# A change to a kernel

A Trainium2 kernel in raw Bass. Each change is traced through the code before it is run; then its result is given, and at the end why.

## The inputs

From the reference program:

~~~python
D_MODEL = 1024
BATCH = 1
SEQ = 256
DEPTH = 2
HEAD_DIM = 64
S5_WIDTH = D_MODEL // 4
S5_GROUP = 16
S5_GROUPS = S5_WIDTH // S5_GROUP
S5_STATE = 64
MOBA_WIDTH = 3 * D_MODEL // 8
MOBA_HEADS = MOBA_WIDTH // HEAD_DIM
GDN_WIDTH = 3 * D_MODEL // 8
GDN_HEADS = GDN_WIDTH // HEAD_DIM
MIX_WIDTH = S5_WIDTH + MOBA_WIDTH + GDN_WIDTH
IN_SIZES = (S5_WIDTH, MOBA_WIDTH, MOBA_WIDTH, MOBA_WIDTH,
            GDN_WIDTH, GDN_WIDTH, GDN_WIDTH, GDN_WIDTH, GDN_HEADS, GDN_HEADS)
IN_COLS = sum(IN_SIZES)
MOBA_BLOCK = 256
MOBA_TOPK = 3
MOBA_QBLOCK = 32
GDN_CHUNK = 64
CONV_WIDTH = 4
D_FF = 7 * D_MODEL // 2
N_EXPERTS = 8
TOP_K = 2
N_DENSE = (DEPTH + 1) // 2
N_MOE = DEPTH // 2
DEEPNORM_ALPHA = (2 * DEPTH) ** 0.25
DEEPNORM_BETA = (8 * DEPTH) ** -0.25
LN_EPS = 1e-5
RMS_EPS = 1e-6
kernel_name = "hymba_s5_moba_gdn_deepnorm_moe"
F32 = jnp.float32
~~~

The reference program's inputs, by name, type and shape:

~~~text
x: float32 [1, 256, 1024]
w_in: float32 [2, 1024, 2956]
w_out: float32 [2, 1024, 1024]
s5_lam_re: float32 [2, 16, 64]
s5_lam_im: float32 [2, 16, 64]
s5_log_dt: float32 [2, 16]
s5_b_re: float32 [2, 16, 64, 16]
s5_b_im: float32 [2, 16, 64, 16]
s5_c_re: float32 [2, 16, 16, 64]
s5_c_im: float32 [2, 16, 16, 64]
s5_d: float32 [2, 16, 16]
s5_glu_w: float32 [2, 256, 256]
s5_glu_b: float32 [2, 256]
gdn_conv_w: float32 [2, 4, 1152]
gdn_a_log: float32 [2, 6]
gdn_dt_bias: float32 [2, 6]
gdn_norm_w: float32 [2, 64]
ln1_g: float32 [2, 1024]
ln1_b: float32 [2, 1024]
ln2_g: float32 [2, 1024]
ln2_b: float32 [2, 1024]
ffn_w_gate: float32 [1, 1024, 3584]
ffn_w_up: float32 [1, 1024, 3584]
ffn_w_down: float32 [1, 3584, 1024]
moe_router: float32 [1, 1024, 8]
moe_w_gate: float32 [1, 8, 1024, 3584]
moe_w_up: float32 [1, 8, 1024, 3584]
moe_w_down: float32 [1, 8, 3584, 1024]
~~~

## The kernel

This version passes the check below. Parts that the changes do not touch are left out, as marked.

~~~python
from contextlib import ExitStack
import numpy as np
import concourse.bass as bass
from concourse import mybir
ALU = mybir.AluOpType
ACT = mybir.ActivationFunctionType
F32 = mybir.dt.float32
F32R = mybir.dt.float32r
I32 = mybir.dt.int32
U32 = mybir.dt.uint32
AX_X = mybir.AxisListType.X
P = 128
D = 1024
T = 256
L = 2
NB = T // P
# ... lines 17 to 23 left out
FF = 3584
FC = FF // 512
# ... lines 26 to 42 left out
for _j in range(1, FC):
    SEQ += [(w, _j, p) for w in "GU" for p in range(2)] + [("D", _j - 1, p) for p in range(2)]
SEQ += [("D", FC - 1, p) for p in range(2)]
# ... lines 46 to 48 left out
ROUND = SEQ[4:NP - 2] + [(w, FC, p) for w in "GU" for p in range(2)] + SEQ[NP - 2:]
# ... lines 50 to 52 left out
_names = ["ident", "cum", "ncum", "same", "ch0", "ch1", "ones", "causal", "before", "iota"]
_halves = ["idc", "cumc", "neguc", "lv0", "lv1", "lv2", "lv3", "lv4", "lv5", "nidc"]
# ... lines 55 to 61 stand in the diff
    same = (a // CH) == (b // CH)
    c = np.zeros((P, CW), np.float32)
# ... lines 64 to 68 left out
    put("ncum", np.where((a <= b) & same, -1.0, 0.0))
# ... lines 70 to 72 left out
    put("ones", 1.0)
    put("causal", np.where(b <= a, 0.0, NEG))
    pos, col = a % CH, r[None, :CH]
    put("idc", pos == col)
    put("nidc", np.where(pos == col, -1.0, 0.0))
    put("cumc", pos <= col)
    put("neguc", np.where(pos <= col, 0.0, NEG))
    for v in range(6):
        s = 1 << v
        put(f"lv{v}", ((col // s) % 2 == 1) & (pos // s == col // s - 1))
# ... lines 83 to 88 stand in the diff
for _n, _w in (("lre", L * ST), ("lim", L * ST), ("ldt", L * ST), ("d", L * 2), ("gb", L * 2), ("conv", L * 36),
               ("alog", L * NH), ("dtb", L * NH), ("nw", L * HD), ("c", L * ST * 32), ("router", KT * NE)):
    PO[_n] = PW
# ... lines 92 to 99 left out
A_HI = A_XS + 2 * D * NB
A_LO = A_HI + PARTS * PIECE
A_HT = A_LO + PARTS * PIECE
A_SG = A_HT + 4096
A_H = A_SG + 1024
# ... lines 105 to 109 left out
O_SQ, O_RN, O_TG = 512, 2816, 512
O_Y, O_SIG = 11264, 12032
# ... lines 112 to 118 stand in the diff
            return ctx.enter_context(nc.sbuf_tensor(name, [P, cols], dt))
        sems = {}
        def sem(name):
            sems[name] = ctx.enter_context(nc.semaphore(name))
            return sems[name]
        arena = sb("arena", ARENA)
# ... lines 125 to 127 left out
        x = sb("x", NB * D)[:, :].rearrange("p (b d) -> p b d", b=NB)
        xT = arena[:, A_XT:A_XT + KT * T].rearrange("p (k t) -> p k t", k=KT)
        cst = sb("cst", CW)
        par = sb("par", PW)
        score_rows = sb("score_rows", NH * 3 * P)
        lnrow = score_rows[:, 0:2 * D].rearrange("p (g d) -> p g d", g=2)
        phase = arena[:, A_PHASE:A_PHASE + 2 * ST * T]
# ... lines 135 to 141 stand in the diff
            return cst[rows, CO[name]:CO[name] + (CH if name in _halves else P)]
        ident = C("ident")
# ... lines 144 to 195 left out
        S = zf(O_ST, 384).rearrange("p (j e) -> p j e", j=3)
# ... lines 197 to 205 left out
        xg_in = arena[:, A_HT + 3072:A_HT + 3072 + D]
        pick = score_rows[:, 2 * D:2 * D + T].rearrange("p (b s) -> p b s", b=2)
# ... lines 208 to 211 left out
        sg = arena[:, A_SG:A_SG + 1024]
        hh = arena[:, A_H:A_H + 1024]
# ... lines 214 to 220 left out
        nA = sm(244, 12)
# ... lines 222 to 228 left out
        hi_ready, lo_ready, piece_used = sem("hi_ready"), sem("lo_ready"), sem("piece_used")
# ... lines 230 to 235 left out
        x_ready, xt_psum, xt_act, xt_dve = (sem(n) for n in ("x_ready", "xt_psum", "xt_act", "xt_dve"))
        proj_psum, proj_evac = sem("proj_psum"), sem("proj_evac")
        s5_step, s5_reduced, s5_sines = sem("s5_step"), sem("s5_reduced"), sem("s5_sines")
# ... lines 239 to 248 left out
        nrm_psum, nrm_ln, nrm_ready, qk_ready = (sem(n) for n in ("nrm_psum", "nrm_ln", "nrm_ready", "qk_ready"))
        conv_v, z_silu = sem("conv_v"), sem("z_silu")
# ... lines 251 to 257 stand in the diff
        kk_psum, la_ready, m_ready = sem("kk_psum"), sem("la_ready"), sem("m_ready")
        u_ready, t_psum, t_ready = sem("u_ready"), sem("t_psum"), sem("t_ready")
# ... lines 260 to 265 left out
        ot_psum, mix_ready = sem("ot_psum"), sem("mix_ready")
        res_psum, ln_var, ln_std = sem("res_psum"), sem("ln_var"), sem("ln_std")
# ... lines 268 to 286 stand in the diff
        def by_block(q, l=0):
            return ps[:, q if l else (4, 3, 0, 1)[q], :].rearrange("p (k t) -> p k t", k=4)
        AFTER_H = [AT["G", 1, 0]] + [AT["D", j - 1, 0] for j in range(1, FC)]
# ... lines 290 to 303 left out
        def in_chunk(l, c):
            c0, n = WIN[c]
            return w_in[l].rearrange("(k p) n -> p k n", p=P)[:, :, c0:c0 + n], KT * n
# ... lines 307 to 324 left out
        def _(sp):
            def load_mixer(l):
                for c in range(8):
                    if c >= SLOTS:
                        sp.wait_ge(proj_psum, 13 * l + ((2, 4, 6, 8), (3, 5, 6, 8))[l][c - SLOTS])
                    elif l and c < 3:
                        sp.wait_ge(lo_ready, (NP - 4, NP - 2, NP)[c])
                    elif l:
                        sp.wait_ge(piece_used, AT["U", FC - 1, 1] + 1)
                    if l == 0 and c == 0:
                        first, rest = slice(0, 2 * P), slice(2 * P, 4 * P)
                        sp.dma_start(slot_wide(0)[:, :, first], in_chunk(0, 0)[0][:, :, first]).then_inc(half_loaded, 16)
# ... lines 337 to 339 left out
                    dst, src = (slot_wide(c % SLOTS, WIN[c][1]), in_chunk(l, c)[0]) if c < 6 else \
                        (slot_tall(c % SLOTS), tall(w_out[l], c - 6))
                    sp.dma_start(dst, src).then_inc(slot_loaded[c % SLOTS], 16)
            def first_pieces(l, *w):
                for r in range(RAWS):
                    if r < 4:
                        sp.wait_ge(proj_psum, 13 * l + (10, 10, 13, 13)[r])
                    elif r < 6:
                        sp.wait_ge(wo_used, l + 1)
                    else:
                        sp.wait_ge(res_psum, 4 * (l + 1))
                    sp.dma_start(tiles_of(raw[r], SEQ[r][0]), piece(*w, r)).then_inc(raw_loaded[r], 16)
            def expert_weights(e):
                return [w[0, bass.ds(e, 1)].rearrange("one a b -> (one a) b") for w in (mg, mu, md)]
            def next_piece(r, *w):
                if r != RAWS + 1:
                    sp.wait_ge(lo_ready, r - RAWS + 1 + (r == RAWS))
                sp.dma_start(tiles_of(raw[r % RAWS], SEQ[r][0]), piece(*w, r)).then_inc(raw_loaded[r % RAWS], 16)
            def expert_piece(i, r, own, following):
                w, j, p = (OPENING + ROUND)[r] if r < NP + R0 else ROUND[r - NP - R0]
                later = r >= NP + R0 or j == FC
                if r != RAWS + 1:
# ... lines 362 to 371 stand in the diff
                    own, following = expert_weights(i - first), expert_weights(i - (first - 1))
                    for r in range(RAWS, NP + RAWS):
                        expert_piece(i, r, own, following)
                        if r == TOKENS_AT:
                            tokens_of(i + 1, i + 1)
                last, own = first + NE - 1, expert_weights(NE - 1)
                for r in range(RAWS, NP):
                    sp.wait_ge(lo_ready, at(last, NP, r - RAWS + 1))
                    w = LAST[r - R0][0]
                    sp.dma_start(tiles_of(raw[r % RAWS], w), piece(*own, LAST[r - R0])).then_inc(raw_loaded[r % RAWS], 16)
                    if r == TOKENS_AT:
                        tokens_of(last + 1, last + 1)
            sp.dma_start(x[:, 0, :], x_in[0, 0:P, :]).then_inc(x_loaded[0], 16)
            sp.dma_start(ident, consts[:, 0:P]).then_inc(ident_loaded, 16)
            sp.dma_start(x[:, 1, :], x_in[0, P:T, :]).then_inc(x_loaded[1], 16)
            load_mixer(0)
            dense = (wg[0], wu[0], wd[0])
            tables = [(rows, n) for rows in (xg_rows, y_rows) for n in range(ROWS // P)]
            first_pieces(0, *dense)
            for r in range(RAWS, NP):
                next_piece(r, *dense)
                if r - RAWS < len(tables):
                    rows, n = tables[r - RAWS]
                    last = r - RAWS == len(tables) - 1
# ... lines 396 to 403 stand in the diff
            with sp.If(most > P):
                for r in range(RAWS):
                    sp.wait_ge(lo_ready, at(NE, NP, r - RAWS + 1))
                    w = (OPENING + ROUND)[r][0]
                    sp.dma_start(tiles_of(raw[r], w), piece(*expert_weights(0), (OPENING + ROUND)[r]))\
                        .then_inc(raw_loaded[r], 16)
                stream(NE)
            sp.wait_ge(out_ready, 1)
            sp.dma_start(out[0, 0:P, :], x[:, 0, :]).then_inc(out_stored, 16)
            for c in range(2):
                own = slice(512 * c, 512 * (c + 1))
                sp.wait_ge(out_ready, 2 + c)
                sp.dma_start(out[0, P:T, own], x[:, 1, own]).then_inc(out_stored, 16)
            sp.wait_ge(out_stored, 16 * 3)
# ... lines 418 to 454 left out
        def _(pool):
            step = Order(pool, pool_step)
            pool.dma_start(cst[:, C_REV:CW], consts[:, C_REV:CW]).then_inc(tail_loaded, 16)
            pool.dma_start(par[:, :], params).then_inc(par_loaded, 16)
            pool.wait_ge(slot_loaded[0], 16)
            pool.dma_start(cst[:, P:C_REV], consts[:, P:C_REV]).then_inc(cst_loaded, 16)
            pool.dma_start(b_mat, s5_b[0]).then_inc(b_loaded, 16)
            pool.dma_start(gw, glu_w[0]).then_inc(glu_loaded, 16)
            for l in range(L):
                if l:
                    pool.wait_ge(piece_used, NP)
                    pool.dma_start(b_mat, s5_b[1]).then_inc(b_loaded, 16)
                    pool.dma_start(gw, glu_w[1]).then_inc(glu_loaded, 16)
                pool.wait_ge(pt_psum, NH * (l + 1))
                pool.dma_start(lnrow, ln[2 * l].partition_broadcast(P)).then_inc(ln_loaded, 16)
                for g in range(3):
                    pool.wait_ge(la_ready, 3 * l + g + 1)
                    ij = slice(4 * g, 4 * g + 4)
                    ins = pool.tensor_tensor(M[1][:, ij, :], LA[:, ij, 1, :],
                                             C("lv1").unsqueeze(1).to_broadcast([P, 4, CH]), ALU.mult)
# ... lines 475 to 477 left out
                for v in range(2, 6):
# ... lines 479 to 483 left out
                    pool.tensor_tensor(M[v % 2], LA[:, :, 1, :],
                                       C(f"lv{v}").unsqueeze(1).to_broadcast([P, 12, CH]), ALU.mult)\
                        .then_inc(m_ready, 1)
                pool.wait_ge(x_ready, 2 * NB * l + NB)
                if l == 0:
                    pool.wait_ge(s5_params, 1)
# ... lines 490 to 497 stand in the diff
                                            x[:, b, :], None).then_inc(x_scattered, 16)
            pool.wait_ge(xt_psum, 16)
            pool.wait_ge(x_scattered, 64)
            pool.tensor_scalar(x, x, ALPHA, None, ALU.mult).then_inc(x_scaled, 1)
            pool.wait_ge(y_stored, 16 * NE)
            for b in range(NB):
                for k in range(2):
# ... lines 505 to 511 stand in the diff
                    pool.indirect_dma_start(y_in2[:, b, k, :], None, y_rows,
                                            bass.IndirectOffsetOnAxis(ap=row_of[:, 4 + 2 * k + b:5 + 2 * k + b], axis=0))\
# ... lines 514 to 517 left out
        def _(act):
            af = nc.scalar.activation
            step = Order(act, act_step)
            def high_part(i, r):
                act.wait_ge(raw_loaded[r % RAWS], at(i, 16 * NP // RAWS, 16 * (r // RAWS + 1)))
                if i is not None or r >= PARTS:
                    act.wait_ge(piece_used, at(i, NP, r - PARTS + 1))
                af(hi[r % PARTS][:, :], raw[r % RAWS], ACT.Copy).then_inc(hi_ready, 1)
            def tokens_high(n):
                act.wait_ge(xg_psum, n)
                af(xg[0][:, :], ps[:, 2:4, :].rearrange("p a n -> p (a n)"), ACT.Copy).then_inc(xg_hi, 1)
            def channel_mixer():
                for r in range(NP):
# ... lines 531 to 533 left out
                    if (w, p) == ("G", 1):
                        act.wait_ge(piece_used, r + 1)
                        if j:
                            act.wait_ge(h_ready, j)
                        af(sg[:, :], ps[:, 4:6, :].rearrange("p a n -> p (a n)"), ACT.Silu).then_inc(gate_silu, 1)
# ... lines 539 to 544 left out
            def expert(i, entries, r0, more, combined=False):
                def turned(j):
                    act.wait_ge(ht_psum, at(i, FC, j + 1))
                    af(hT_e[turned_in(j)][0][:, :], ps[:, 6, :], ACT.Copy).then_inc(ht_hi, 1)
                for r, (w, j, p) in enumerate(entries, r0):
                    if (w, j, p) == ("U", FC - 1, 1):
                        act.wait_ge(piece_used, at(i, NP, r + 1))
# ... lines 552 to 554 left out
                    if (w, p) == ("G", 1):
                        act.wait_ge(piece_used, at(i, NP, r + 1))
                        act.wait_ge(h_ready, at(i, FC, j))
                        af(sg[:, 0:512], ps[:, 4, :], ACT.Silu).then_inc(gate_silu, 1)
# ... lines 559 to 563 left out
                if combined:
                    for c in range(2):
                        if c == 0:
                            act.wait_ge(down_part, i + 4)
                        else:
                            act.wait_ge(piece_used, at(i, NP, r0 + len(entries)))
                        af(last_y[0][:, 512 * c:512 * (c + 1)], ps[:, c, :], ACT.Copy).then_inc(last_hi, 1)
                act.wait_ge(y_stored, i * 16 + 16)
                for c in range(2):
# ... lines 573 to 576 left out
                    else:
                        act.wait_ge(piece_used, at(i, NP, r0 + len(entries)))
                    af(ye[:, 512 * c:512 * (c + 1)], ps[:, c, :], ACT.Copy).then_inc(ye_ready, 1)
                act.wait_ge(ye_ready, i * 2 + 2)
                rows = y_rows[i * P:(i + 1) * P, :] if isinstance(i, int) else y_rows[bass.ds(i * P, P), :]
# ... lines 582 to 591 left out
            for l in range(L):
                n_x = 2 * l
                for q in range(2 if l == 0 else 0):
                    act.wait_ge(xt_psum, q + 1)
                    af(xT[:, 2 * q:2 * q + 2, :], ps[:, q, :], ACT.Copy).then_inc(xt_act, 1)
# ... lines 597 to 603 stand in the diff
                    af(s5s[:, 48:64], s5s[:, 80:96], ACT.Sin, bias=cst[:, C_HPI:C_HPI + 1], scale=-1.0)\
                        .then_inc(s5_sines, 1)
# ... lines 606 to 613 left out
                if l:
                    act.wait_ge(x_ready, 4)
# ... lines 616 to 643 left out
                af(rn, rn, ACT.Exp, scale=-0.5).then_inc(nrm_ready, 1)
# ... lines 645 to 647 left out
                af(l1, l1, ACT.Exp, scale=-1.0).then_inc(gate_ln, 1)
                act.wait_ge(gate_ln, 2 * l + 1)
                af(l1, l1, ACT.Ln, bias=cst[:, C_ONE:C_ONE + 1]).then_inc(gate_ln, 1)
# ... lines 651 to 656 left out
                af(eg, gsum[:, 0:12], ACT.Exp).then_inc(gs_exp, 1)
                af(eS, gsum[:, 24:48], ACT.Exp).then_inc(gs_exp, 1)
                act.wait_ge(gs_dve, l + 1)
                af(ekl, ekl, ACT.Exp).then_inc(gs_exp, 1)
# ... lines 661 to 735 left out
            act.wait_ge(gate_exp_in, 1)
            af(rt[:, 100:102], rt[:, 98:100], ACT.Exp).then_inc(gate_exp, 1)
            high_part(0, PARTS)
            act.wait_ge(piece_used, NP + 2)
            af(sg[:, :], ps[:, 4:6, :].rearrange("p a n -> p (a n)"), ACT.Silu).then_inc(gate_silu, 1)
            high_part(0, PARTS + 1)
            high_part(0, PARTS + 2)
            act.wait_ge(route_ready, 1)
# ... lines 744 to 746 left out
            act.wait_ge(ht_psum, FC + 1)
# ... lines 748 to 750 left out
            with act.If(most > P):
# ... lines 752 to 754 left out
                act.wait_ge(more_added, 2 * NB)
            af(std[:, 2:3], cst[:, C_ONE:C_ONE + 1], ACT.Sqrt, bias=cst[:, C_EPS5:C_EPS5 + 1]).then_inc(last_sum, 1)
            act.wait_ge(cb_used, 2 * NB)
            af(hh, x[:, 1, :], ACT.Copy, accum_out=row_sum).then_inc(last_sum, 1)
            act.wait_ge(last_sum, 2)
            af(neg_mean, row_sum, ACT.Copy, scale=-1.0 / D).then_inc(last_sum, 1)
            act.wait_ge(ln_var, NB * 3 + 1)
            af(std[:, 0:1], mvar[:, 1:2], ACT.Sqrt, bias=cst[:, C_EPS5:C_EPS5 + 1]).then_inc(ln_std, 1)
            act.wait_ge(last_sum, 3)
            af(hh, x[:, 1, :], ACT.Square, bias=neg_mean, accum_out=row_sum).then_inc(last_sum, 1)
            act.wait_ge(last_sum, 4)
            af(std[:, 1:2], row_sum, ACT.Sqrt, bias=cst[:, C_EPS5:C_EPS5 + 1], scale=1.0 / D).then_inc(ln_std, 1)
            act.wait_ge(y_stored, 16 * (NE + 1))
        @block.vector
        def _(dve):
# ... lines 770 to 774 left out
            def s5_parameters():
# ... lines 776 to 780 left out
                dve.wait_ge(s5_step, 1)
# ... lines 782 to 821 left out
                step.then(tt(t2, xr, lim, ALU.mult))
                step.then(tt(t1, t1, t2, ALU.subtract))
# ... lines 824 to 830 stand in the diff
                fr, fi = (s5s[:, 16 * k + 8 * l:16 * k + 8 * l + 8].unsqueeze(2).to_broadcast([P, ST, 16])
                          for k in (18, 19))
# ... lines 833 to 847 left out
            def convolve(l, first, channels=2):
                cw = par[:, PO["conv"] + 36 * l:PO["conv"] + 36 * (l + 1)].rearrange("p (c w) -> p c w", c=9)
# ... lines 850 to 896 left out
            def norm(n, banks, sum_of, between=None):
                for b in range(NB):
# ... lines 899 to 914 left out
                    stt(x[:, b, :], x[:, b, :], rstd, lnrow[:, 1, :], ALU.mult, ALU.add).then_inc(x_ready, 1)
                    dve.wait_ge(x_ready, NB * n + b + 1)
# ... lines 917 to 924 left out
            def tokens_low(n):
                dve.wait_ge(xg_hi, n)
                tt(xg[1][:, :], ps[:, 2:4, :].rearrange("p a n -> p (a n)"), xg[0][:, :].bitcast(F32), ALU.subtract)\
                    .then_inc(xg_lo, 1)
            def channel_mixer():
                for r in range(NP):
                    w, j, p = SEQ[r]
                    if (w, p) == ("U", 1):
                        dve.wait_ge(piece_used, r + 1)
                        dve.wait_ge(gate_silu, j + 1)
                        if j:
                            dve.wait_ge(ht_psum, j)
                        tt(hh[:, :], ps[:, 6:8, :].rearrange("p a n -> p (a n)"), sg[:, :], ALU.mult).then_inc(h_ready, 1)
# ... lines 938 to 945 left out
            def expert(i, entries, r0, more, combined=False):
                def turned(j):
                    dve.wait_ge(ht_hi, at(i, FC, j + 1))
                    tt(hT_e[turned_in(j)][1][:, :], ps[:, 6, :], hT_e[turned_in(j)][0][:, :].bitcast(F32), ALU.subtract)\
                        .then_inc(ht_lo, 1)
                for r, (w, j, p) in enumerate(entries, r0):
                    if (w, p) == ("U", 1):
                        dve.wait_ge(piece_used, at(i, NP, r + 1))
                        dve.wait_ge(gate_silu, at(i, FC, j + 1))
                        dve.wait_ge(ht_psum, at(i, FC, j))
                        tt(hh[:, 0:512], ps[:, 5, :], sg[:, 0:512], ALU.mult).then_inc(h_ready, 1)
# ... lines 957 to 975 left out
            for l in range(L):
# ... lines 977 to 1181 left out
                if l == 0:
                    channel_mixer()
                    norm(1, (0, 1, 2, 3), lambda q: dve.wait_ge(down_part, q + 1) if q < 3 else
                         dve.wait_ge(piece_used, NP))
            def r8(a, n=16):
                return rt[:, a:a + n].rearrange("p (b e) -> p b e", b=2)
            lg, t8, oh1, oh2, sel_, l2 = (r8(16 * k) for k in range(6))
            m1, m2, ex, g1, g2 = (rt[:, 96 + 2 * k:98 + 2 * k] for k in (3, 4, 2, 5, 6))
            dif = rt[:, 98:100]
# ... lines 1191 to 1197 stand in the diff
                step.then(tt(t8, src, b8(m), ALU.is_equal))
                step.then(tt(t8, t8, rev, ALU.mult))
# ... lines 1200 to 1204 left out
            tt(dif, m2, m1, ALU.subtract).then_inc(gate_exp_in, 1)
            tt(sel_, oh1, oh2, ALU.add).then_inc(sel_ready, 1)
            dve.wait_ge(gate_exp, 1)
            step.then(ts(g1, ex, 1.0, None, ALU.add))
# ... lines 1209 to 1215 stand in the diff
            step.then(stt(t8, rev, -float(P), t8, ALU.mult, ALU.add))
            step(tt(lg, oh1, t8, ALU.mult))
# ... lines 1218 to 1220 left out
            step(ts(row_of[:, 0:2], m1, float(P * NE), None, ALU.add))
            ts(row_of[:, 2:4], m2, float(P * NE), None, ALU.add).then_inc(rows_ready, 1)
            r1, r2 = rt[:, 110:112], rt[:, 112:114]
            step(ts(r1, m1, float(P * NE), None, ALU.add))
            step.then(ts(r2, m2, float(P * NE), None, ALU.add))
            for b in range(NB):
                step.then(ts(pick[:, b, :], C("iota"), r1[:, b:b + 1], None, ALU.is_equal))
                ins = stt(pick[:, b, :], C("iota"), r2[:, b:b + 1], pick[:, b, :], ALU.is_equal, ALU.add)
                if b:
                    ins.then_inc(pick_ready, 1)
# ... lines 1231 to 1233 left out
            dve.wait_ge(rows_ready, 1)
            step.then(v_.tensor_reduce(m1[:, 0:1], ps[:, 1, 16:24], AX_X, ALU.max))
            v_.tensor_copy(count_i[:, 0:1], m1[:, 0:1]).then_inc(route_ready, 1)
# ... lines 1237 to 1248 stand in the diff
                .then_inc(ht_lo, 1)
            comb_last, own = rt[:, 114:116], rt[:, 116:118]
            step(tt(own, oh1[:, :, NE - 1], g1, ALU.mult))
            step(tt(comb_last, oh2[:, :, NE - 1], g2, ALU.mult))
            for k, r_ in enumerate((r1, r2)):
                step.then(ts(rt[:, 118 + 2 * k:120 + 2 * k], r_, -float(P * (NE - 1)), None, ALU.add))
                step(ts(rt[:, 122 + 2 * k:124 + 2 * k], r_, float(P * NE), float(2 * P * NE), ALU.is_lt, ALU.mult))
            step.then(tt(comb_last, comb_last, own, ALU.add))
            for b in range(NB):
                step.then(ts(pick[:, b, :], C("iota"), rt[:, 118 + b:119 + b], None, ALU.is_equal))
                ins = stt(pick[:, b, :], C("iota"), rt[:, 120 + b:121 + b], pick[:, b, :], ALU.is_equal, ALU.add)
                if b:
                    ins.then_inc(pick_ready, 1)
                else:
                    step(ins)
# ... lines 1264 to 1270 stand in the diff
                tt(last_y[1][:, 512 * c:512 * (c + 1)], ps[:, c, :], last_y[0][:, 512 * c:512 * (c + 1)].bitcast(F32),
                   ALU.subtract).then_inc(last_lo, 1)
# ... lines 1273 to 1278 left out
            with dve.If(most > P):
# ... lines 1280 to 1285 left out
                for b in range(NB):
                    dve.wait_ge(y_more[b], 32)
                    for k, g in enumerate((g1, g2)):
                        stt(x[:, b, :], y_in2[:, b, k, :], g[:, b:b + 1], x[:, b, :], ALU.mult, ALU.add)                            .then_inc(more_added, 1)
                        dve.wait_ge(more_added, 2 * b + k + 1)
# ... lines 1291 to 1310 left out
        def _(pe):
# ... lines 1312 to 1314 left out
            def transpose_x(n, banks, blocks=range(NB)):
                for b in blocks:
                    if n:
                        pe.wait_ge(x_ready, NB * (n - 1) + b + 1)
# ... lines 1319 to 1337 left out
            def tokens(bank, n, w, c0, b):
                for k in range(KT):
                    ins = mm(ps[:, bank, 0:n], xT[:, k, b * P:(b + 1) * P], w[:, k, c0:c0 + n], start=(k == 0),
                             stop=(k == KT - 1))
                return ins
            PRODUCTS = ((0, hi), (1, hi), (0, lo))
            def tokens_turned(n, loaded):
                pe.wait_ge(xg_loaded, loaded)
                if n is not None:
                    pe.wait_ge(xg_lo, n)
                for k in range(KT):
                    ins = tr(ps[:, 2 + k // 4, (k % 4) * P:(k % 4 + 1) * P], xg_in[:, k * P:(k + 1) * P], ident)
                ins.then_inc(xg_psum, 1)
# ... lines 1351 to 1359 left out
            def outward(j, p, r, b, c, hT):
                for q in range(2):
                    h0 = 512 * b + P * (2 * p + q)
                    for n, (a, part) in enumerate(PRODUCTS):
                        ins = mm(ps[:, 2 * b + c, :], hT[a][:, h0:h0 + P],
                                 tiles_of(part[r % PARTS], "D")[:, q, 512 * c:512 * (c + 1)],
                                 start=(j == 0 and p == 0 and q == 0 and n == 0),
                                 stop=(j == FC - 1 and p == 1 and q == 1 and n == 2))
                return ins
            def channel_mixer():
                for r in range(NP):
                    w, j, p = SEQ[r]
                    pe.wait_ge(lo_ready, r + 1)
                    if (w, p) == ("G", 0):
# ... lines 1374 to 1383 left out
                        if j:
                            pe.wait_ge(gate_silu, j)
                    if (w, p) == ("U", 0) and j:
                        pe.wait_ge(h_ready, j)
# ... lines 1388 to 1395 left out
                    elif r == NP - 1:
                        for b in range(NB):
                            for c in range(2):
                                ins = outward(j, 0, r - 1, b, c, hT_d[j % 2])
                            if b:
                                ins.then_inc(piece_used, 1)
# ... lines 1402 to 1409 left out
                    ins.then_inc(piece_used, 1)
                    if r in AFTER_H:
                        j = AFTER_H.index(r)
                        pe.wait_ge(h_ready, j + 1)
# ... lines 1414 to 1418 left out
            def expert(i, entries, r0, more):
                def turn(j):
                    pe.wait_ge(h_ready, at(i, FC, j + 1))
                    pe.wait_ge(ht_lo, at(i, FC, j))
                    for q in range(4):
                        ins = tr(ps[:, 6, q * P:(q + 1) * P], hh[:, q * P:(q + 1) * P], ident)
                    ins.then_inc(ht_psum, 1)
                for r, (w, j, p) in enumerate(entries, r0):
                    pe.wait_ge(lo_ready, at(i, NP, r + 1))
                    if (w, p) == ("G", 0):
                        if j % FC == 0:
                            pe.wait_ge(xg_hi, i + 1 + j // FC)
                            pe.wait_ge(xg_lo, i + 1 + j // FC)
                        pe.wait_ge(gate_silu, at(i, FC, j))
                    if (w, p) == ("U", 0):
                        pe.wait_ge(h_ready, at(i, FC, j))
                    if (w, p) == ("D", 0):
                        pe.wait_ge(ht_lo, at(i, FC, j + 1))
                    if w != "D":
                        ins = inward(w, j, p, r, 0, 1, xg, P)
                    else:
                        for c in range(2):
                            ins = outward(j, p, r, 0, c, hT_e[turned_in(j)])
                            if (j, p, c) == (FC - 1, 1, 0):
                                ins.then_inc(down_part, 1)
                    ins.then_inc(piece_used, 1)
                    if (w, p) == ("D", 0) and (more or j < FC - 1):
                        turn(j + 1)
                    if (w, j, p) == ("U", FC - 1, 0):
                        tokens_turned(i + 1, i * 16 + 32)
                if entries is OPENING:
                    turn(0)
            def experts(first):
                if first:
# ... lines 1453 to 1455 left out
                if first == 0:
                    pe.wait_ge(pick_ready, 2)
                    for b in range(NB):
                        ins = tr(ps[:, 7, b * P:(b + 1) * P], pick[:, b, :], ident)
# ... lines 1460 to 1462 left out
            for l in range(L):
# ... lines 1464 to 1562 left out
                for q, bank in enumerate((0, 4)):
# ... lines 1564 to 1569 left out
                    mm(decay, C("same"), tg[:, 6 * q:6 * q + 6, :], start=False, stop=True).then_inc(gb_psum, 1)
# ... lines 1571 to 1772 left out
            rw = par[:, PO["router"]:PO["router"] + KT * NE].rearrange("p (k e) -> p k e", k=KT)
            def first_inward(r, b):
                pe.wait_ge(lo_ready, NP + r + 1)
                pe.wait_ge(xs_lo, 4 + 2 * b + SEQ[r][2] + 1)
                return inward(*SEQ[r], r, b, NB, xs, T)
            transpose_x(3, None, (0,))
            first_inward(0, 0)
            first_inward(1, 0)
            transpose_x(3, None, (1,))
            for b in range(NB):
                pe.wait_ge(xt_act, (7, 8)[b])
                if b:
                    pe.wait_ge(xt_dve, 4)
# ... lines 1786 to 1792 stand in the diff
            mm(ps[:, 1, 0:8], C("before"), sel_[:, 0:8], start=True, stop=True)
# ... lines 1794 to 1807 stand in the diff
                             start=(b == 0), stop=(b == 1))
# ... lines 1809 to 1822 left out
            pe.wait_ge(route_ready, 1)
# ... lines 1824 to 1827 left out
def tiles(a):
    return np.moveaxis(a.reshape(*a.shape[:-1], a.shape[-1] // P, P), -1, 0)
def kernel(x, w_in, w_out, s5_lam_re, s5_lam_im, s5_log_dt, s5_b_re, s5_b_im, s5_c_re, s5_c_im, s5_d, s5_glu_w,
# ... lines 1831 to 1835 left out
    arr = {k: np.asarray(v) for k, v in dict(
        x_in=x, w_in=w_in, w_out=w_out, wg=ffn_w_gate, wu=ffn_w_up, wd=ffn_w_down, mg=moe_w_gate, mu=moe_w_up,
        md=moe_w_down).items()}
# ... lines 1839 to 1848 left out
    rows = lambda a: np.broadcast_to(np.asarray(a).reshape(1, -1), (P, np.asarray(a).size))
    par = np.zeros((P, PW), f32)
    for name, v in (("lre", by_state(s5_lam_re)), ("lim", by_state(s5_lam_im)),
                    ("ldt", by_state(np.broadcast_to(np.asarray(s5_log_dt)[:, :, None], (L, G, N)))),
                    ("d", tiles(np.asarray(s5_d).reshape(L, S5W)).reshape(P, -1)),
                    ("gb", tiles(np.asarray(s5_glu_b)).reshape(P, -1)),
                    ("conv", tiles(np.asarray(gdn_conv_w)).transpose(0, 1, 3, 2).reshape(P, -1)),
                    ("alog", rows(gdn_a_log)), ("dtb", rows(gdn_dt_bias)), ("nw", rows(gdn_norm_w)),
                    ("c", c_lay.reshape(P, -1)),
                    ("router", np.asarray(moe_router)[0].reshape(KT, P, NE).transpose(1, 0, 2).reshape(P, -1))):
        par[:, PO[name]:PO[name] + v.shape[1]] = v
    arr["consts"] = constant_table()
    arr["params"] = par
    arr["s5_b"] = b_lay.reshape(L, P, 4 * P)
    arr["glu_w"] = np.asarray(s5_glu_w).reshape(L, 2, P, S5W).transpose(0, 2, 1, 3).reshape(L, P, 512)
    arr["zeros"] = np.zeros((P, D), f32)
    arr["ln"] = np.stack([np.stack([np.asarray(g)[l], np.asarray(b)[l]]) for l in range(L)
                          for g, b in ((ln1_g, ln1_b), (ln2_g, ln2_b))])
    nc = bacc.Bacc("TRN2", target_bir_lowering=False, num_devices=1)
    order = ("x_in", "w_in", "w_out", "consts", "params", "s5_b", "glu_w", "ln", "wg", "wu", "wd", "mg", "mu", "md", "zeros")
    sent, args = {}, []
    for name in order:
        a = np.ascontiguousarray(arr[name])
        sent[f"in_{name}"] = a
# ... lines 1873 to 1878 stand in the diff
    return r.results[0]["out_0"]
~~~

## The check

Each version is built for the chip and then run in the instruction-level simulator with its race detector on. The run must end, and the outputs must be finite and agree with the reference within bounds. A version can fail by a data race, a semaphore race, a deadlock, NaN or inf, wrong values, a read of memory that it has not written, or a refusal by the build. The simulator fills memory that was never written with NaN and refuses most reads of bytes that still belong to an earlier tile.

## Change 1, to the kernel above

~~~diff
--- before.py
+++ after.py
@@ -55,7 +55,8 @@
 CO = {n: 128 * i for i, n in enumerate(_names)} | {n: 128 * len(_names) + 64 * i for i, n in enumerate(_halves)}
 C_REV = 128 * len(_names) + 64 * len(_halves)
 C_EPS6, C_EPS5, C_HPI, C_ONE = C_REV + 8, C_REV + 9, C_REV + 10, C_REV + 11
-CW = C_REV + 12
+C_TOK = C_REV + 12
+CW = C_TOK + NB
 def constant_table():
     r = np.arange(P)
     a, b = r[:, None], r[None, :]
@@ -83,6 +84,8 @@
     put("before", a < b)
     put("iota", np.broadcast_to(b, (P, P)))
     c[:, C_REV:C_REV + NE] = NE - np.arange(NE)
+    for n in range(NB):
+        c[:, C_TOK + n] = n * P + np.arange(P)
     c[:, C_EPS6], c[:, C_EPS5], c[:, C_HPI], c[:, C_ONE] = 1e-6, 1e-5, np.pi / 2, 1.0
     return c
 PO, PW = {}, 0
@@ -112,7 +115,7 @@
 O_QKV, O_Z = 0, 2304
 O_UT, O_QKM, O_MV, O_CIN, O_GW = 3072, 3584, 5120, 5888, 8736
 O_KV, O_KG, O_KD, O_UP, O_WT, O_VP, O_O, O_ST = 3072, 4608, 5376, 6144, 6912, 7680, 8448, 3072
-def build(nc, x_in, w_in, w_out, consts, params, s5_b, glu_w, ln, wg, wu, wd, mg, mu, md, zeros, xg_rows, y_rows, out):
+def build(nc, x_in, w_in, w_out, consts, params, s5_b, glu_w, ln, wg, wu, wd, mg, mu, md, zeros, xg_rows, y_rows, x_rows, out):
     ctx = ExitStack()
     with ctx:
         def sb(name, cols, dt=F32):
@@ -135,7 +138,7 @@
         s5s = sb("s5s", 24 * L * ST)
         small = sb("small", 256)
         count_i = sb("count_i", 2, I32)
-        row_of = sb("row_of", 8, U32)
+        row_of = sb("row_of", 9, U32)
         rt = sb("rt", 160)
         ps = ctx.enter_context(nc.psum_tensor("ps", [P, 8, 512], F32))
         def C(name, rows=slice(0, P)):
@@ -251,7 +254,6 @@
         m0_ready = sem("m0_ready")
         gate_in, gate_ln, beta_exp, g_ready, tg_ready = (sem(n) for n in ("gate_in", "gate_ln", "beta_exp",
                                                                             "g_ready", "tg_ready"))
-        nA_exp = sem("nA_exp")
         gs_psum, gs_evac, gs_dve, gs_exp = (sem(n) for n in ("gs_psum", "gs_evac", "gs_dve", "gs_exp"))
         gb_psum, dt_exp = sem("gb_psum"), sem("dt_exp")
         kv_psum, kv_evac = sem("kv_psum"), sem("kv_evac")
@@ -268,19 +270,20 @@
         xs_hi, xs_lo = sem("xs_hi"), sem("xs_lo")
         gate_silu, h_ready, ht_psum, ht_hi, ht_lo, down_part = (
             sem(n) for n in ("gate_silu", "h_ready", "ht_psum", "ht_hi", "ht_lo", "down_part"))
-        lg_psum, gate_exp_in, gate_exp, sel_ready, pos_psum, route_ready = (
-            sem(n) for n in ("lg_psum", "gate_exp_in", "gate_exp", "sel_ready", "pos_psum", "route_ready"))
+        route_psum, gate_exp_in, gate_exp, sel_ready, route_ready = (
+            sem(n) for n in ("route_psum", "gate_exp_in", "gate_exp", "sel_ready", "route_ready"))
         xg_zeroed, rows_ready, x_scattered, x_scaled, xg_loaded = (
             sem(n) for n in ("xg_zeroed", "rows_ready", "x_scattered", "x_scaled", "xg_loaded"))
         xg_psum, xg_hi, xg_lo = (sem(n) for n in ("xg_psum", "xg_hi", "xg_lo"))
         ye_ready, y_stored, y_all = sem("ye_ready"), sem("y_stored"), sem("y_all")
-        pick_ready, rows2_ready, more_added = sem("pick_ready"), sem("rows2_ready"), sem("more_added")
+        pick_ready, more_added = sem("pick_ready"), sem("more_added")
         pick_psum, pickT_ready = sem("pick_psum"), sem("pickT_ready")
         last_hi, last_lo, cb_psum, cb_used = sem("last_hi"), sem("last_lo"), sem("cb_psum"), sem("cb_used")
         y_more = [sem(f"y_more_{b}") for b in range(NB)]
         y_gathered = [sem(f"y_gathered_{b}") for b in range(NB)]
         out_ready, out_stored = sem("out_ready"), sem("out_stored")
         last_sum = sem("last_sum")
+        x_stored, half_step = sem("x_stored"), sem("half_step")
         dve_step, act_step, pool_step = sem("dve_step"), sem("act_step"), sem("pool_step")
         def at(i, each, n):
             return n if i is None else i * each + (each + n)
@@ -362,10 +365,10 @@
                     sp.wait_ge(lo_ready, at(i, NP, r - RAWS + 1 + (r == RAWS)))
                 sp.dma_start(tiles_of(raw[r % RAWS], w), piece(*(following if later else own), (w, j % FC, p)))\
                     .then_inc(raw_loaded[r % RAWS], 16)
-            def tokens_of(i, turned=None):
+            def tokens_of(i, turned):
                 rows = xg_rows[bass.ds(i * P, P), :] if not isinstance(i, int) else xg_rows[i * P:(i + 1) * P, :]
-                if turned is not None:
-                    sp.wait_ge(xg_psum, turned)
+                sp.wait_ge(x_scattered, 64)
+                sp.wait_ge(xg_psum, turned)
                 sp.dma_start(xg_in, rows).then_inc(xg_loaded, 16)
             def stream(first):
                 with sp.Fori(first, first + NE - 1) as i:
@@ -396,8 +399,9 @@
                     sp.dma_start(rows[n * P:(n + 1) * P, :], zeros).then_inc(y_stored if last else xg_zeroed, 16)
             load_mixer(1)
             first_pieces(1, *expert_weights(0))
-            sp.wait_ge(x_scattered, 64)
-            tokens_of(0)
+            for b in range(NB):
+                sp.wait_ge(x_ready, NB * 2 + b + 1)
+                sp.dma_start(x_rows[b * P:(b + 1) * P, :], x[:, b, :]).then_inc(x_stored, 16)
             stream(0)
             sp.wait_ge(route_ready, 1)
             most = sp.value_load(count_i[0:1, 0:1], min_val=0, max_val=T)
@@ -490,8 +494,11 @@
                     phase_table(pool, step, 1)
                     pool.wait_ge(phase_ready, 2)
                 pool.dma_start(lnrow, ln[2 * l + 1].partition_broadcast(P)).then_inc(ln_loaded, 16)
+            pool.wait_ge(x_stored, 16 * NB)
+            pool.wait_ge(rows_ready, 2)
+            pool.indirect_dma_start(xg_in, None, x_rows, bass.IndirectOffsetOnAxis(ap=row_of[:, 8:9], axis=0))\
+                .then_inc(xg_loaded, 16)
             pool.wait_ge(xg_zeroed, 16 * FILLS)
-            pool.wait_ge(rows_ready, 1)
             for k in range(2):
                 for b in range(NB):
                     pool.indirect_dma_start(xg_rows, bass.IndirectOffsetOnAxis(ap=row_of[:, 2 * k + b:2 * k + b + 1], axis=0),
@@ -505,7 +512,7 @@
                     pool.indirect_dma_start(y_in[:, b, k, :], None, y_rows,
                                             bass.IndirectOffsetOnAxis(ap=row_of[:, 2 * k + b:2 * k + b + 1], axis=0))\
                         .then_inc(y_gathered[b], 16)
-            pool.wait_ge(rows2_ready, 1)
+            pool.wait_ge(rows_ready, 3)
             pool.wait_ge(y_all, 1)
             for b in range(NB):
                 for k in range(2):
@@ -597,7 +604,7 @@
                 if l == 0:
                     act.wait_ge(par_loaded, 16)
                     af(s5s[:, 0:16], par[:, PO["ldt"]:PO["ldt"] + 16], ACT.Exp).then_inc(s5_step, 1)
-                    af(nA, par[:, PO["alog"]:PO["alog"] + 12], ACT.Exp).then_inc(nA_exp, 1)
+                    af(nA, par[:, PO["alog"]:PO["alog"] + 12], ACT.Exp).then_inc(s5_step, 1)
                     act.wait_ge(tail_loaded, 16)
                     act.wait_ge(s5_reduced, 1)
                     af(s5s[:, 32:48], s5s[:, 64:80], ACT.Sin).then_inc(s5_sines, 1)
@@ -824,7 +831,7 @@
                 tt(fi, t1, den, ALU.mult).then_inc(s5_params, 1)
                 dve.wait_ge(s5_params, 1)
                 ts(gbh[:, :], par[:, PO["gb"]:PO["gb"] + 4], 0.5, None, ALU.mult).then_inc(glu_bias, 1)
-                dve.wait_ge(nA_exp, 1)
+                dve.wait_ge(s5_step, 2)
                 step.then(ts(nA, nA, -1.0, None, ALU.mult))
             def c_padded(l):
                 cc = par[:, PO["c"] + 256 * l:PO["c"] + 256 * (l + 1)].rearrange("p (j r f) -> p j r f", j=ST, r=2)
@@ -1191,7 +1198,7 @@
             rev = cst[:, C_REV:C_REV + NE].unsqueeze(1).to_broadcast([P, 2, NE])
             def b8(a):
                 return a.unsqueeze(2).to_broadcast([P, 2, NE])
-            dve.wait_ge(lg_psum, 1)
+            dve.wait_ge(route_psum, 1)
             step.then(v_.tensor_copy(lg, ps[:, 0, 0:16].rearrange("p (b e) -> p b e", b=2)))
             def first_max(src, m, one_hot):
                 step.then(v_.tensor_reduce(m, src, AX_X, ALU.max))
@@ -1209,7 +1216,7 @@
             step.then(v_.reciprocal(g1, g1))
             step.then(tt(g2, ex, g1, ALU.mult))
             dve.wait_ge(sel_ready, 1)
-            dve.wait_ge(pos_psum, 1)
+            dve.wait_ge(route_psum, 2)
             rank = ps[:, 1, 0:16].rearrange("p (b e) -> p b e", b=2)
             step.then(ts(t8, rank, float(P), float(P * (NE - 1)), ALU.is_ge, ALU.mult))
             step.then(tt(t8, t8, rank, ALU.add))
@@ -1237,12 +1244,16 @@
             dve.wait_ge(route_ready, 1)
             low_part(0, PARTS)
             most = dve.value_load(count_i[0:1, 0:1], min_val=0, max_val=T)
+            dve.wait_ge(route_psum, 3)
+            v_.tensor_copy(row_of[:, 8:9], ps[:, 1, 24:25]).then_inc(rows_ready, 1)
             low_part(0, PARTS + 1)
+            dve.wait_ge(half_step, 1)
+            dve.wait_ge(gate_silu, FC + 1)
+            tt(hh[:, 0:512], ps[:, 6, :], sg[:, 0:512], ALU.mult).then_inc(half_step, 1)
+            tokens_low(1)
             dve.wait_ge(piece_used, NP + 4)
-            dve.wait_ge(gate_silu, FC + 1)
-            tt(hh[:, :], ps[:, 6:8, :].rearrange("p a n -> p (a n)"), sg[:, :], ALU.mult).then_inc(h_ready, 1)
+            tt(hh[:, 512:1024], ps[:, 7, :], sg[:, 512:1024], ALU.mult).then_inc(h_ready, 1)
             low_part(0, PARTS + 2)
-            tokens_low(1)
             low_part(0, PARTS + 3)
             dve.wait_ge(ht_hi, FC + 1)
             tt(hT_e[turned_in(0)][1][:, :], ps[:, 6, :], hT_e[turned_in(0)][0][:, :].bitcast(F32), ALU.subtract)\
@@ -1264,7 +1275,7 @@
             for k, r_ in enumerate((r1, r2)):
                 step.then(tt(rt[:, 126 + 2 * k:128 + 2 * k], r_, rt[:, 122 + 2 * k:124 + 2 * k], ALU.max))
             step(v_.tensor_copy(row_of[:, 4:6], rt[:, 126:128]))
-            v_.tensor_copy(row_of[:, 6:8], rt[:, 128:130]).then_inc(rows2_ready, 1)
+            v_.tensor_copy(row_of[:, 6:8], rt[:, 128:130]).then_inc(rows_ready, 1)
             experts(0)
             for c in range(2):
                 dve.wait_ge(last_hi, c + 1)
@@ -1786,7 +1797,7 @@
                 for k in range(KT):
                     ins = mm(ps[:, 0, NE * b:NE * (b + 1)], xT[:, k, b * P:(b + 1) * P], rw[:, k, :],
                              start=(k == 0), stop=(k == KT - 1))
-            ins.then_inc(lg_psum, 1)
+            ins.then_inc(route_psum, 1)
             first_inward(0, 1).then_inc(piece_used, 1)
             pe.wait_ge(sel_ready, 1)
             sel_ = rt[:, 64:80]
@@ -1794,14 +1805,19 @@
             mm(ps[:, 1, 8:16], C("ones"), sel_[:, 0:8], start=True, stop=False)
             mm(ps[:, 1, 8:16], C("before"), sel_[:, 8:16], start=False, stop=True)
             mm(ps[:, 1, 16:24], C("ones"), sel_[:, 0:8], start=True, stop=False)
-            mm(ps[:, 1, 16:24], C("ones"), sel_[:, 8:16], start=False, stop=True).then_inc(pos_psum, 1)
+            mm(ps[:, 1, 16:24], C("ones"), sel_[:, 8:16], start=False, stop=True).then_inc(route_psum, 1)
             first_inward(1, 1).then_inc(piece_used, 1)
-            for r in (2, 3):
-                first_inward(r, 0)
-                first_inward(r, 1).then_inc(piece_used, 1)
+            first_inward(2, 0)
+            pe.wait_ge(pick_ready, 1)
+            for b in range(NB):
+                ins = mm(ps[:, 1, 24:25], pick[:, b, :], cst[:, C_TOK + b:C_TOK + b + 1], start=(b == 0), stop=(b == 1))
+            ins.then_inc(route_psum, 1)
+            first_inward(2, 1).then_inc(piece_used, 1)
+            first_inward(3, 0).then_inc(half_step, 1)
             tokens_turned(None, 16)
+            first_inward(3, 1).then_inc(piece_used, 1)
+            pe.wait_ge(half_step, 2)
             pe.wait_ge(h_ready, FC + 1)
-            pe.wait_ge(pick_ready, 1)
             for q in range(4):
                 for b in range(NB):
                     ins = mm(ps[:, 6, q * P:(q + 1) * P], hh[:, 512 * b + q * P:512 * b + (q + 1) * P], pick[:, b, :],
@@ -1873,6 +1889,7 @@
         args.append(nc.dram_tensor(f"in_{name}", a.shape, mybir.dt.from_np(a.dtype), kind="ExternalInput").ap())
     for name in ("xg_rows", "y_rows"):
         args.append(nc.dram_tensor(name, (ROWS, D), F32, kind="Internal").ap())
+    args.append(nc.dram_tensor("x_rows", (T, D), F32, kind="Internal").ap())
     out = nc.dram_tensor("out_0", (1, T, D), F32, kind="ExternalOutput").ap()
     build(nc, *args, out)
     r = run_bass_kernel_spmd(nc, [sent], core_ids=[0])
~~~

### Trace

1. The hunks, in order.
- Constants: `C_TOK = C_REV + 12`, `CW` grows by NB = 2; column `C_TOK + n` holds n*128 + p.
- `build` gains `x_rows`; `row_of` grows from 8 to 9 uint32 columns.
- Semaphores: `nA_exp`, `lg_psum`, `pos_psum`, `rows2_ready` removed; `route_psum`, `x_stored`, `half_step` added, a net of one fewer.
- SP: `tokens_of` always waits `x_scattered` 64 and `xg_psum`; `tokens_of(0)` is replaced by two stores of `x` into `x_rows` on `x_stored`.
- Pool: waits `x_stored` 32 and `rows_ready` 2, gathers `x_rows` into `xg_in` by `row_of[:, 8:9]` on `xg_loaded`; the `rows_ready` 1 wait goes; `rows2_ready` 1 becomes `rows_ready` 3.
- ACT and DVE: the `nA` Exp increments `s5_step`, waited at 2.
- DVE: waits `route_psum` 1, 2, 3; copies `ps[:, 1, 24:25]` to `row_of[:, 8:9]`; the `hh` product is split into bank 6 and bank 7; `tokens_low(1)` moves between the halves.
- PE: two new matmuls into `ps[:, 1, 24:25]`; the loop over pieces 2 and 3 written out, with `tokens_turned(None, 16)` moved ahead of `first_inward(3, 1)`; `half_step` incremented and waited.
- Host: `x_rows` declared, (256, 1024) fp32, Internal.

2. `s5_step`. ACT increments it for the `ldt` Exp (1) and now for the `nA` Exp (2). DVE waits 1 in `s5_parameters`, then 2. The Trainium skill, page "PSUM — Partial Sum Buffer", states that the ScalarE queue is strict FIFO and that an increment attached to an engine instruction fires on completion, so each value has one meaning. Whether other lines increment `s5_step` is in left-out code.

3. `route_psum`. Only PE increments it: router matmuls (1), count matmuls (2), token matmul (3). The Trainium skill, page "TensorE: Matmul & The Clock Gate", states that matmuls start and end in program order. DVE's waits at 1, 2, 3 each name one producer.

4. `rows_ready`. Only DVE increments it: `row_of[:, 2:4]` (1), `row_of[:, 8:9]` (2), `row_of[:, 6:8]` (3). Pool's wait at 2 stands before both gather and scatter and implies 1. Is `row_of[:, 0:2]` covered? Its `step(...)` write precedes the increment to 1 on DVE exactly as before the change, and 2 comes later still. The wait at 3 replaces `rows2_ready` on the same instruction.

5. Bank 1. DVE reads `rank = ps[:, 1, 0:16]` and `tensor_reduce(m1[:, 0:1], ps[:, 1, 16:24], ...)`. PE now writes column 24 of that bank after `pe.wait_ge(pick_ready, 1)`. Can the reduce overlap that matmul? As printed, the loop with `ins.then_inc(pick_ready, 1)` comes first, then `dve.wait_ge(rows_ready, 1)`, then the reduce. The increment therefore fires before the reduce runs.

6. Running that order. DVE finishes the `stt` for b = 1 and `pick_ready` becomes 1. PE, already past `first_inward(2, 0)`, is released and issues the two matmuls into bank 1, all 128 partitions (M = 128 from `pick[:, b, :]`). DVE goes on to lines 1231 to 1233, the `rows_ready` wait, and the reduce out of bank 1, also 128 partitions. PE's waits before the matmul are `sel_ready` 1, `lo_ready` NP+3 and `xs_lo` inside `first_inward`, and `pick_ready` 1. The reduce is signalled only through `route_ready`, which PE waits near its end, long after. In the other direction DVE waits `route_psum` 3 only after `low_part(0, PARTS)`, past the reduce.

7. Could `lo_ready` NP+3 close it? The first low part after the reduce is `low_part(0, PARTS)`, which gives NP+PARTS+1. ACT's `high_part(0, PARTS)` waits `piece_used` at NP+1 and `PARTS + 2` at NP+3. Whether NP+3 is reached only after the reduce depends on PARTS, which is not printed: it would need PARTS ≤ 2. For PARTS = 2 the order would be `low_part(0, 2)` giving NP+3, after `dve.wait_ge(route_ready, 1)`, and the gap would close. DVE's `low_part(0, PARTS + 1)` stands before `dve.wait_ge(half_step, 1)`, so PARTS ≥ 2 is deadlock-free either way. However `outward(j, 0, r - 1, ...)` at r = NP-1 and ACT's `high_part(0, PARTS + 2)` needing `piece_used` NP+3 fit any value from 2 up, so the printed lines do not fix PARTS. For PARTS ≥ 3 nothing printed orders the two accesses. Lines 1231 to 1233 are left out as well.

8. The bytes differ (columns 16:24 against 24), but the Trainium skill, page "PSUM — Partial Sum Buffer", states that a TensorE write and a VectorE read in the same bank and quadrant collide even at disjoint columns. The old code touched bank 1 from PE no further at this point; its `pick_ready` wait guarded the read of `pick` by the matmuls into bank 6. The unordered pair is new with this change.

9. Value of the gather index. `pick[t, b, s]` is 1 where token b*128+t has row s of expert 0; the matmul sums `pick * (b*128 + t)` over t and b, giving the token of slot s, or 0 for an empty slot. `start=(b == 0)` clears bits only, so columns 0:24 keep their data. `C_TOK` lies in `cst[:, C_REV:CW]`, loaded on `tail_loaded`. Indices are 0 to 255, inside `x_rows`; a source may repeat.

10. `x_rows` and `x`. SP waits `x_ready` 5 and 6 (norm 2, blocks 0 and 1), stores 128 rows each; the only wait is the full 32. Pool's scaling of `x` follows that wait on Pool, so the stores have read unscaled `x`. All 256 rows are written before the gather. SP's `tokens_of` now carries `x_scattered` 64 itself, which keeps the removed wait.

11. `xg_loaded` and `xg_in`. The gather gives 16; SP's next load waits `xg_psum` 1, which follows PE's wait at 16, so 32 is unambiguous. The gather writes `xg_in` earlier than the old load did, after `rows_ready` 2; earlier users of those arena bytes belong to both layers' mixers and layer 0's channel mixer, finished by then.

12. `half_step`. PE gives 1 after `first_inward(3, 0)`; DVE waits 1, multiplies bank 6, gives 2; PE waits 2. The second increment depends on the first. DVE reads bank 6 while PE writes banks 2, 3 and presumably 7; `inward` is left out. No cycle: `tokens_low(1)` needs `xg_hi`, which needs PE's `tokens_turned`, which needs the gather, which needs `rows_ready` 2, issued earlier on DVE. ACT's `tokens_high` position in lines 744 to 746 follows `high_part(0, PARTS + 2)`, needing `piece_used` NP+3, given before `tokens_turned`.

13. Weighing. Semaphore merges, the gather and the split product hold on the printed lines. The one open fault is the token matmul into bank 1 against DVE's reduce from bank 1, released by an increment that precedes the reduce. It closes only if PARTS is 2 or a left-out line orders it. The forecast is a PSUM bank conflict reported as a data race, with a pass as the alternative.

Verdict before the run: it fails with a data race (chance of passing: 42 in 100).

### Result

The version failed with a data race.

~~~text
PsumBankConflict: PSUM bank conflict (core 0): PE WRITE(ps) and the earlier DVE READ(ps) both use PSUM bank 1, partitions 0-31, and nothing orders them: the earlier instruction is DVE instruction #712 and engine PE is only synchronized with DVE instructions through #711.
Prior Instruction I-4109 : DVE TensorReduce wait:S[rows_ready]>=1 out=[dt.float32@rt_set+102:[[160, 128], [1, 1]]] in=[dt.float32@ps_set+528:[[4096, 128], [1, 8]]] op=AluOpType.max axis=AxisListType.X  update:S[dve_step]++1
Current Instruction I-8173 :  PE Matmult wait:S[pick_ready]>=1 out=[dt.float32@ps_set+536:[[4096, 128], [1, 1]]] in=[dt.float32@cst_set+1932:[[1934, 128], [1, 1]], dt.float32@score_rows_set+2048:[[2304, 128], [1, 128]]] start_tensor_calc=True stop_tensor_calc=False tile_size=(128, 128) tile_position=(0, 0) 
~~~

## Trying a fix

Steps 5 to 8 found this fault: DVE's reduce #712 reads bank 1, while the PE matmul, released by `pick_ready` and synchronized only through #711, writes there. A repair can order it after the reduce; `route_ready` follows the reduce's completion and is already a PE wait.

~~~diff
--- before.py
+++ after.py
@@ -1810,4 +1810,5 @@
             first_inward(2, 0)
             pe.wait_ge(pick_ready, 1)
+            pe.wait_ge(route_ready, 1)
             for b in range(NB):
                 ins = mm(ps[:, 1, 24:25], pick[:, b, :], cst[:, C_TOK + b:C_TOK + b + 1], start=(b == 0), stop=(b == 1))
~~~

The count copy that raises `route_ready` reads the reduce's result, so PE can write column 24 only after that read of bank 1. The printed DVE lines before the copy need only `route_psum` 2, which PE has given, so no cycle appears. No count changes. What remains is a left-out wait in lines 1231 to 1233, or a second fault in the early gather, the bytes of `xg_in` or the moved `tokens_turned`; a pass is more likely. Chance of passing: 80 in 100.

The patched version stopped with an error in the simulator.

~~~text
RuntimeError: Attempt to update semaphore #227 xg_loaded but it's being used by a software dma
~~~

### A second try, on top of the first

The run names no bank conflict: the first fault is gone, and another that it hid now shows. The message says that `xg_loaded`, semaphore #227, is updated while a software DMA uses it. Pool's gather of `x_rows` into `xg_in` is a software DMA and increments `xg_loaded`; SP's `tokens_of` increments it too, by a hardware DMA. Before change 1 the printed increments were SP's alone, so the gather's increment set it off. A repair can give the gather its own semaphore, waited at 16 for the first tokens. SP's first load then brings `xg_loaded` to 16 instead of 32, so `expert` has to wait for `i * 16 + 16`. The other added DMAs keep one issuer per semaphore: `x_stored` is SP's.

~~~diff
--- before.py
+++ after.py
@@ -284,5 +284,5 @@
         out_ready, out_stored = sem("out_ready"), sem("out_stored")
         last_sum = sem("last_sum")
-        x_stored, half_step = sem("x_stored"), sem("half_step")
+        x_stored, half_step, xg_gathered = sem("x_stored"), sem("half_step"), sem("xg_gathered")
         dve_step, act_step, pool_step = sem("dve_step"), sem("act_step"), sem("pool_step")
         def at(i, each, n):
@@ -498,5 +498,5 @@
             pool.wait_ge(rows_ready, 2)
             pool.indirect_dma_start(xg_in, None, x_rows, bass.IndirectOffsetOnAxis(ap=row_of[:, 8:9], axis=0))\
-                .then_inc(xg_loaded, 16)
+                .then_inc(xg_gathered, 16)
             pool.wait_ge(xg_zeroed, 16 * FILLS)
             for k in range(2):
@@ -1354,5 +1354,5 @@
             PRODUCTS = ((0, hi), (1, hi), (0, lo))
             def tokens_turned(n, loaded):
-                pe.wait_ge(xg_loaded, loaded)
+                pe.wait_ge(xg_gathered if n is None else xg_loaded, loaded)
                 if n is not None:
                     pe.wait_ge(xg_lo, n)
@@ -1457,5 +1457,5 @@
                         turn(j + 1)
                     if (w, j, p) == ("U", FC - 1, 0):
-                        tokens_turned(i + 1, i * 16 + 32)
+                        tokens_turned(i + 1, i * 16 + 16)
                 if entries is OPENING:
                     turn(0)
~~~

Pool alone now raises `xg_gathered`, and SP alone raises `xg_loaded`. For i = 0 the wait is 16, SP's first load; each later expert adds 16, on the second pass too. Change 1 removed four semaphores and added three, so one more restores the earlier total. A left-out wait on `xg_loaded` would keep the old count and could deadlock, and wrong values or a race past this point remain possible; a pass is still more likely. Chance of passing: 82 in 100.

The patched version passed the check.

The run confirms that both messages are gone, on the simulator, not on a chip. The first patched run had the `route_ready` wait alone and stopped at the second message. Both cure their faults and keep the change. The token matmul now comes after both the reduce and the count copy. The first forecast's "need only `route_psum` 2" is false: `dve.wait_ge(gate_exp, 1)` also stands there, and `gate_exp` is raised by ACT.

## Why change 1 failed

The rule that decides the first fault is the one of step 8. Before the change, `dve.wait_ge(pos_psum, 1)` put the bank 1 matmuls ahead of the reduce, and no printed matmul into that bank followed `pick_ready` at this point.

For the second fault the rule comes from the simulator's message: a semaphore in use by a software DMA takes no other updates. In the printed code only SP's loads raised `xg_loaded` until the gather joined them. Whether the sharing would harm a chip is not shown: PE's wait at 16 and SP's wait for `xg_psum` 1 kept the two counts apart.

A chip would be harmed when the two bank 1 accesses overlap: the page named in step 8 reports `PSUM_COLLISION`, status 1004, and wrong data in colliding reads, which here could reach the value bound for `count_i` (not run on a chip).

The trace in hindsight. The forecast was right about the first failure. Steps 5, 6 and 8 decided it. Step 6's "signalled only through `route_ready`" is too strong: the message shows the reduce itself incrementing `dve_step`, which no printed PE wait names, and step 7 weighs `lo_ready` as a further path. The result settles the doubt of steps 7 and 13: neither `lo_ready` NP+3 nor a left-out line orders the pair.

Step 7 rested on the unprinted PARTS; step 2 on unseen increments of `s5_step`; step 11 on unseen users of the `xg_in` bytes; step 12 on the left-out `inward` and a guessed place for `tokens_high`.

The trace missed the second fault. Step 11 added up the counts of `xg_loaded` and did not ask which kind of DMA raises each, so step 13 was wrong to let the gather hold and to name one open fault. The patched version passed with the split product and the other semaphore merges in place.

To carry over. When a change adds a matmul into spare columns of a PSUM bank that another engine reads, find that engine's earlier reads of the bank in the same quadrants, and check that some wait ahead of the matmul is met only after the last of them has completed. When it moves a DMA to another engine, check also that its semaphore is not shared between a software DMA and other updates.
